# A change to a kernel

A Trainium2 kernel in raw Bass. Each change is traced through the code before it is run; then its result is given, and at the end why.

## The inputs

From the reference program:

~~~python
D_MODEL = 1024
BATCH = 1
SEQ = 512
DEPTH = 1
PLE_DIM = 256
ATTN_HEADS = 8
ATTN_HEAD_DIM = 64
ATTN_WIDTH = ATTN_HEADS * ATTN_HEAD_DIM
Q_BLOCK = 128
CONV_WIDTH = ATTN_WIDTH
CONV_K = 3
N_BRANCH = 2
PEER_HEADS = 8
PEER_NKEYS = 128
PEER_N_EXPERTS = PEER_NKEYS * PEER_NKEYS
PEER_QDIM = 256
PEER_HALF = PEER_QDIM // 2
PEER_TOPK = 16
TOKEN_CHUNK = 128
EPS = 1e-6
IN_SIZES = [ATTN_WIDTH, ATTN_WIDTH, ATTN_WIDTH, ATTN_HEADS,
            CONV_WIDTH, CONV_WIDTH, CONV_WIDTH, D_MODEL, D_MODEL]
IN_TOTAL = sum(IN_SIZES)
IN_SPLITS = np.cumsum(IN_SIZES)[:-1].tolist()
kernel_name = "fox_shortconv_peer_hybrid"
_drawn_inputs = setup_inputs
def setup_inputs(seed: int = 0) -> dict:
    key = jax.random.key(seed)
    ks = jax.random.split(key, 20)
    D = D_MODEL
    f32 = jnp.float32
    nrm = lambda k, shape, s: jax.random.normal(k, shape, f32) * s
    return {
        "x": nrm(ks[0], (BATCH, SEQ, D), 1.0),
        "p": nrm(ks[1], (DEPTH, BATCH, SEQ, PLE_DIM), 1.0),
        "g_mix": 1.0 + nrm(ks[2], (DEPTH, D), 0.02),
        "w_in": nrm(ks[3], (DEPTH, D, IN_TOTAL), D ** -0.5),
        "b_f": jax.random.uniform(ks[4], (DEPTH, ATTN_HEADS), f32, 1.0, 6.0),
        "conv_w": nrm(ks[5], (DEPTH, CONV_K, CONV_WIDTH), CONV_K ** -0.5),
        "w_branch": nrm(ks[6], (DEPTH, N_BRANCH, ATTN_WIDTH, D), ATTN_WIDTH ** -0.5),
        "w_out": nrm(ks[7], (DEPTH, D, D), D ** -0.5),
        "g_ffn": 1.0 + nrm(ks[8], (DEPTH, D), 0.02),
        "w_peer_q": nrm(ks[9], (DEPTH, D, PEER_HEADS, PEER_QDIM), D ** -0.5),
        "peer_k1": nrm(ks[10], (DEPTH, PEER_HEADS, PEER_NKEYS, PEER_HALF), PEER_HALF ** -0.5),
        "peer_k2": nrm(ks[11], (DEPTH, PEER_HEADS, PEER_NKEYS, PEER_HALF), PEER_HALF ** -0.5),
        "peer_u": nrm(ks[12], (DEPTH, PEER_N_EXPERTS, D), D ** -0.5),
        "peer_v": nrm(ks[13], (DEPTH, PEER_N_EXPERTS, D), PEER_HEADS ** -0.5),
        "g_ple": 1.0 + nrm(ks[14], (DEPTH, D), 0.02),
        "w_ple_gate": nrm(ks[15], (DEPTH, D, D), D ** -0.5),
        "w_ple_proj": nrm(ks[16], (DEPTH, PLE_DIM, D), PLE_DIM ** -0.5),
        "g_final": 1.0 + nrm(ks[17], (D,), 0.02),
    }
def setup_inputs(seed=0):
    import zlib
    import numpy as np
    out = dict(_drawn_inputs(seed))
    spreads = {}
    factors = {'g_ple': 42.925, 'g_final': 8.249}
    for name, (base, spread) in spreads.items():
        noise = np.random.default_rng([zlib.crc32(name.encode()), seed]).standard_normal(out[name].shape)
        drawn = base * np.exp(spread * noise) if base else spread * noise
        out[name] = __import__('jax').numpy.asarray(drawn.astype(out[name].dtype))
    for name, factor in factors.items():
        out[name] = (out[name] * factor).astype(out[name].dtype)
    return out
~~~

## The kernel

This version passes the check below. Parts that the changes do not touch are left out, as marked.

~~~python
from contextlib import ExitStack
import concourse.bass as bass
from concourse import mybir
F32 = mybir.dt.float32
F32R = mybir.dt.float32r
BF16 = mybir.dt.bfloat16
U32 = mybir.dt.uint32
ALU = mybir.AluOpType
ACT = mybir.ActivationFunctionType
AX = mybir.AxisListType
P = 128
T = 512
TT = T // P
D = 1024
DC = D // P
HEADS = 8
PAIRS = HEADS // 2
HD = 64
# ... lines 19 to 21 left out
PH = 8
NK = 128
TOPK = 16
HK = PH * TOPK
EPS = 1e-6
MASKED = -3.0e38
UW = 1024
# ... lines 29 to 34 left out
U_PQ = U_OUT + DC
N_PQ = 2 * PH
PLAIN_PQ = 3
U_DENSE = U_PQ + N_PQ
# ... lines 39 to 44 left out
LEAD = 4
# ... lines 46 to 49 left out
LAST = 4
RING = 8
TILE_ORDER = (1, 2, 3, 0)
BATCH = 16
# ... lines 54 to 56 left out
U_V0 = U_DENSE + NK
U_PLE = U_DENSE + 2 * NK
U_GATE = U_PLE + 3
N_UNITS = U_GATE + DC
END_ORDER = (1, 2, 0, 3)
RAW = 4
SL = 8
STEPS = [(half, i, 0, T) for half in range(2) for i in range(TT)]
STEPS[-1:] = [(1, TT - 1, 0, T // 2), (1, TT - 1, T // 2, T)]
# ... lines 66 to 70 left out
def pair_share(pair, s):
    start, n = sum(PAIR_CHUNKS[:pair]), PAIR_CHUNKS[pair]
    ahead = AHEAD if pair == 0 else 0
    def before(s):
        return start if s == 0 else start + ahead + (n - ahead) * s // (2 * TT)
    return range(before(s), before(s + 1))
GT = 32
CH = T // GT
ZERO = 1024
ZEROS = NK * DENSE // ZERO
# ... lines 81 to 89 stand in the diff
    return [k for k in range(HK) if BATCH // 2 + k * 7 // 8 == step]
def batch_at(step):
    return [b for b in range(BATCHES) if BATCH // 2 + 3 + BATCH * 7 // 8 * b == step]
def low_by_dve(n):
# ... lines 94 to 103 stand in the diff
A11, A12, A22, S1, S2, S3, S4 = range(7)
T1, T2, T3, T4 = range(4)
def paired(n):
    return U_DENSE + PAIR_U <= n < U_DENSE + PAIR_END
def pair_of(n):
    return (n - U_DENSE - PAIR_U) // 2
def highs_before(n):
    return sum(not paired(k) for k in range(n))
def kept_before(u):
    return sum(not paired(U_DENSE + k) for k in range(u))
def peer_block_kernel(nc, xT, pT, stream, w_f, b_f, conv_w, gains, keysT, gate_dram, gelu_dram, outT):
    ctx = ExitStack()
    with ctx:
        def sb(name, shape, dt, where=ctx):
            return where.enter_context(nc.sbuf_tensor(name, shape, dt))
        score_dram = nc.dram_tensor("score_dram", (NK, P, T), F32, kind="Internal").ap()
        gates = nc.dram_tensor("gates", (P, NK, DENSE), F32, kind="Internal").ap()
        def sem(name):
            return ctx.enter_context(nc.semaphore(name))
# ... lines 123 to 126 left out
        tokens.close()
        rows = sb("rows", [P, ROWS, D], F32)
        raw = sb("raw", [P, RAW, UW], F32)
        wh = sb("wh", [P, SL, UW], F32R)
        wl = sb("wl", [P, SL, UW], F32R)
        ones = sb("ones", [P, P], F32)
        mean_w = sb("mean_w", [P, 1], F32)
        eps = sb("eps", [P, 1], F32)
        factor = sb("factor", [P, TT], F32)
        ident = sb("ident", [P, P], F32)
        iota_nk = sb("iota_nk", [P, NK], F32)
# ... lines 138 to 144 stand in the diff
        attn_h = sb("attn_h", [P, CC, T], F32R, mix)
        attn_l = sb("attn_l", [P, CC, T], F32R, mix)
        conv_h = sb("conv_h", [P, CC, T], F32R, mix)
# ... lines 148 to 185 left out
        pick_w = sb("pick_w", [P, HK], F32)
        ssq2 = sb("ssq2", [P, TT], F32)
        std2 = sb("std2", [P, TT], F32)
# ... lines 189 to 196 stand in the diff
        zeros = sb("zeros", [P, ZERO], F32, rt)
        keys = sb("keys", [P, N_PQ, NK], F32, rt)
        qT = gout[:, 2:4, :]
# ... lines 200 to 206 stand in the diff
        plain.close()
        rs = ExitStack()
        cand = sb("cand", [P, PH, TOPK, TOPK], F32, rs)
        i12b = sb("i12b", [P, N_PQ, TOPK], BF16, rs)
        top = sb("top", [P, PH, TOPK], F32, rs)
        topj = sb("topj", [P, PH, TOPK], U32, rs)
# ... lines 213 to 219 left out
        rt.close()
# ... lines 221 to 231 left out
        sparse_sum = sb("sparse_sum", [P, D], F32, ex)
# ... lines 233 to 239 left out
        squares = sb("squares", [P, D], F32, pl)
# ... lines 241 to 244 left out
        pairs = [ctx.enter_context(nc.psum_tensor(f"pair{b}", [P, D], F32)) for b in range(4)]
        psum = [pairs[b // 2][:, b % 2 * T:(b % 2 + 1) * T] for b in range(8)]
# ... lines 247 to 253 left out
        unit_used = sem("unit_used")
        consts = sem("consts")
# ... lines 256 to 259 left out
        std_ready = sem("std_ready")
# ... lines 261 to 295 left out
        sc_out = sem("sc_out")
# ... lines 297 to 307 left out
        th_done = sem("th_done")
        tl_done = sem("tl_done")
        sums_ready = sem("sums_ready")
# ... lines 311 to 316 stand in the diff
        picks_in = [sem(f"picks_in{i}") for i in range(BATCHES)]
        rows_in = [sem(f"rows_in{i}") for i in range(ROWS)]
        pick_ready = sem("pick_ready")
# ... lines 320 to 341 left out
        std3_ready = sem("std3_ready")
# ... lines 343 to 353 left out
        wsplit = sem("wsplit")
# ... lines 355 to 367 left out
        def wait_low(eng, n):
            if paired(n):
                eng.wait_ge(pair_lo, 4 * pair_of(n) + 2)
            elif low_by_dve(n):
                eng.wait_ge(low_own, lows_before(n + 1, True))
            else:
                eng.wait_ge(lo_done, lows_before(n + 1, False))
        @block.sync
        def _(sp):
            def load_x(i):
                sp.dma_start(x[:, 2 * i:2 * i + 2, :], xT[2 * i:2 * i + 2].rearrange("c p t -> p c t")).then_inc(x_in[i], 16)
            def load_block(b):
                if b >= IN_BUFS:
                    sp.wait_ge(w_done, b - IN_BUFS + 1)
                elif b == 0:
                    sp.wait_ge(unit_used, U_DENSE + PAIR_END)
# ... lines 384 to 393 left out
            for n in range(N_UNITS):
                m = n - U_V0
# ... lines 396 to 406 left out
                elif U_PLE < n < U_GATE:
                    sp.dma_start(raw[:, n % RAW, :], stream[U_PLE + 5 * (n - U_PLE - 1)]).then_inc(raw_in[n % RAW], 16)
                elif n >= U_GATE:
                    half, kk = divmod(n - U_GATE, 4)
                    first = U_PLE + 5 * half + 1
                    part = stream[first:first + 4, :, 2 * P * kk:2 * P * (kk + 1)]
                    sp.dma_start(raw[:, n % RAW, :].rearrange("p (j w) -> p j w", j=4),
                                 part.rearrange("j p w -> p j w")).then_inc(raw_in[n % RAW], 16)
# ... lines 415 to 422 left out
            for i in range(4):
                sp.wait_ge(stored[i], 32)
        @block.gpsimd
        def _(pool):
            nc.gpsimd.memset(mean_w[:], 1.0 / D).then_inc(consts, 1)
            nc.gpsimd.memset(ones[:], 1.0).then_inc(consts, 1)
            nc.gpsimd.memset(eps[:], EPS).then_inc(consts, 1)
            nc.gpsimd.memset(ident[:], 0.0).then_inc(consts, 1)
            nc.gpsimd.memset(tri[:], 1.0).then_inc(consts, 1)
            nc.gpsimd.memset(mask[:], 0.0).then_inc(consts, 1)
            pool.wait_ge(consts, 6)
            nc.gpsimd.affine_select(out=ident[:], in_=ident[:], compare_op=ALU.not_equal, fill=1.0, base=0,
                                    pattern=[[-1, P]], channel_multiplier=1).then_inc(consts2, 1)
            nc.gpsimd.affine_select(out=tri[:], in_=tri[:], compare_op=ALU.is_ge, fill=0.0, base=0,
                                    pattern=[[1, T]], channel_multiplier=-1).then_inc(consts2, 1)
            nc.gpsimd.affine_select(out=mask[:], in_=mask[:], compare_op=ALU.is_ge, fill=MASKED, base=0,
                                    pattern=[[-1, P]], channel_multiplier=1).then_inc(consts2, 1)
            nc.gpsimd.iota(iota_nk[:], pattern=[[1, NK]], base=0, channel_multiplier=0,
# ... lines 441 to 447 stand in the diff
                    return
                pool.wait_ge(hi_done, n + 1)
# ... lines 450 to 455 stand in the diff
                    pool.wait_ge(zero_out, 16 * ZEROS)
                if i % TOPK == 0:
                    pool.wait_ge(gates_ready, PH * r + h + 1)
# ... lines 459 to 465 stand in the diff
            for n in range(U_PQ + SL - 1):
                low(n)
            pool.wait_ge(unit_used, U_PQ)
            nc.gpsimd.memset(zeros[:], 0.0).then_inc(zero_set, 1)
            for n in range(U_PQ + SL - 1, U_DENSE + SL):
                low(n)
            for u in range(POOL_U):
                low(U_DENSE + u + SL)
# ... lines 474 to 486 left out
            pool.wait_ge(unit_used, U_V0)
            for i in range(4):
                pool.wait_ge(score_kept[i], 16 * (NK // 4))
            for step in range(NK):
                if step >= 1:
                    pool.wait_ge(unit_used, U_V0 + step)
# ... lines 493 to 497 left out
        def _(pe):
# ... lines 499 to 502 left out
            def w(part, n, c):
                return part[:, n % SL, c * P:(c + 1) * P]
            def project(n, bank, c0=0, c1=DC):
# ... lines 506 to 509 left out
                if c1 == DC:
                    last.then_inc(unit_used, 1)
                return last
            def project_pair(n, bank, chunks_ready, before):
                wait_low(pe, n + 1)
                for c in range(DC):
                    pe.wait_ge(chunks_ready, before + c + 1)
                    for k in range(2):
                        last = three(psum[bank + k][:], w(wh, n + k, c), w(wl, n + k, c), hh[:, c, :], hl[:, c, :],
                                     c == 0, c == DC - 1)
                        if c == DC - 1:
                            last.then_inc(unit_used, 1)
# ... lines 522 to 532 left out
            def values(j, part, weights, first, last_part):
                for c in (2 * j, 2 * j + 1):
                    if part is hl:
                        pe.wait_ge(xl_ready, c + 1)
                    elif first:
# ... lines 538 to 544 left out
            for j in range(4):
# ... lines 546 to 553 left out
                values(j, hh, wl, False, True).then_inc(unit_used, 1)
# ... lines 555 to 623 left out
            for dc in range(DC):
# ... lines 625 to 639 left out
                last.then_inc(unit_used, 1)
# ... lines 641 to 646 left out
            def plain_query(n, c0, c1):
# ... lines 648 to 652 left out
                if c1 == DC:
                    last.then_inc(unit_used, 1)
            def score(n):
# ... lines 656 to 658 left out
                if n >= 2:
                    pe.wait_ge(sc_out, n - 1)
# ... lines 661 to 665 left out
            for n in range(N_PQ):
# ... lines 667 to 683 left out
            score(N_PQ - 1)
            def score_chunk(u, c, which):
                if c == 0 and which == 0:
                    if u < 2:
                        pe.wait_ge(pq_out, N_PQ)
                    elif u >= PAIR_END and u < PAIR_END + 2:
                        pe.wait_ge(part_added, 4 * (PAIR_N - 2 + u - PAIR_END) + 1)
                    else:
                        pe.wait_ge(early_done, kept_before(u - 1))
                    wait_low(pe, U_DENSE + u)
                weights, halves = ((wh, hh), (wh, hl), (wl, hh))[which]
                last = nc.tensor.matmul(psum[u % 2][:], w(weights, U_DENSE + u, c), halves[:, c, :],
# ... lines 696 to 706 stand in the diff
            def quarter(p, block, bank, bh, bl, start, stop):
                for c in range(KHALF):
                    at = 4 * (p % 2) * UW + (block * KHALF + c) * P
                    ah, al = wh_flat[:, at:at + P], wl_flat[:, at:at + P]
# ... lines 711 to 714 left out
            def tokens(k, j):
                at = (slice(None), slice(k * KHALF, (k + 1) * KHALF), slice(j * THALF, (j + 1) * THALF))
                return hh[at], hl[at]
            def product(p, block, bank, half, bh, bl):
                return quarter(p, block, psum[bank + p % 2][:, half * THALF:(half + 1) * THALF], bh, bl, True, True)
            def pair_products(p):
                pe.wait_ge(pair_lo, 4 * p + 1)
                if p < 2:
                    pe.wait_ge(early_done, kept_before(PAIR_U - 1 + p))
                else:
                    pe.wait_ge(part_kept, p - 1)
                product(p, A11, 6, 0, *tokens(0, 0)).then_inc(made, 1)
                if p >= 2:
                    pe.wait_ge(part_added, 4 * (p - 1))
                product(p, A12, 0, 0, *tokens(1, 0)).then_inc(made, 1)
                pe.wait_ge(pair_lo, 4 * p + 2)
                product(p, A22, 4, 1, th[:, T4], tl[:, T4]).then_inc(made, 1)
                pe.wait_ge(pair_lo, 4 * p + 3)
                product(p, S1, 2, 0, th[:, T1], tl[:, T1]).then_inc(made, 1)
                product(p, S2, 0, 1, th[:, T2], tl[:, T2]).then_inc(made, 1)
                pe.wait_ge(pair_lo, 4 * p + 4)
                product(p, S3, 2, 1, th[:, T3], tl[:, T3]).then_inc(made, 1)
                product(p, S4, 4, 0, *tokens(1, 1)).then_inc(unit_used, 2)
            for u in range(PAIR_U):
# ... lines 739 to 744 stand in the diff
                pair_products(p)
            for u in range(PAIR_END, NK):
                for c in range(DC):
                    for which in range(3):
                        score_chunk(u, c, which)
                if u == NK - TAIL_U + 1:
                    pe.wait_ge(part_added, 4 * PAIR_N)
                    turn_x(0, 2).then_inc(x_turned, 1)
                    turn_x(1, 1)
                elif u == NK - TAIL_U + 5:
                    pe.wait_ge(sum_copied, 1)
                    turn_x(2, 2)
            def block_values(b, tile):
                at = slice((tile - 1) * P, tile * P)
                for half in range(2):
                    cols = slice(half * T, (half + 1) * T)
# ... lines 761 to 773 stand in the diff
                for c in range(DC):
                    if c == 4 and right is not None:
                        pe.wait_ge(right3, right)
# ... lines 777 to 779 left out
            def turn2(i):
# ... lines 781 to 783 left out
                elif i == 0:
                    pe.wait_ge(wsplit, NK)
                turn(normed[i % 2], i % 2, turned2)
            for tile in range(1, TT):
                for b in range(NK - LAST, NK):
                    if tile == 1:
                        wait_low(pe, U_V0 + b)
                        pe.wait_ge(wsplit, b + 1)
                    last = block_values(b, tile)
                    if tile == TT - 1:
                        last.then_inc(unit_used, 1)
                    elif b == NK - 1:
# ... lines 796 to 801 left out
            def weights(part, n, parts, k, order):
                return part[:, n % SL, :].rearrange(order, j=4, k=parts)[:, k]
            def embedding(half, tile):
# ... lines 805 to 808 left out
                for k in range(2):
                    at = slice(k * T + tile * P, k * T + (tile + 1) * P)
                    n = U_PLE + 1 + half
                    last = three(bank, wh[:, U_PLE % SL, at], wl[:, U_PLE % SL, at],
# ... lines 813 to 823 left out
            def ple_gate(step):
                half, i, first, end = STEPS[step]
# ... lines 826 to 846 left out
            for step in range(len(STEPS)):
# ... lines 848 to 854 left out
        def _(act):
# ... lines 856 to 861 left out
            def next_high(n):
                if n + SL < N_UNITS:
                    act.wait_ge(unit_used, n + 1)
                    high(n + SL)
            def square(k, c):
                if c >= 2:
                    act.wait_ge(sq_used, DC * k + c - 1)
                nc.scalar.activation(psum[4 + c % 2], x[:, c, :], ACT.Square).then_inc(sq_ready, 1)
            def root(k):
                act.wait_ge(sum_ready, k + 1)
                nc.scalar.activation(factor[:], psum[6][:, 0:TT], ACT.Sqrt, bias=eps[:]).then_inc(std_ready, 1)
            def normed_high(k, c):
                act.wait_ge(hf_ready, DC * k + c + 1)
                nc.scalar.activation(hh[:, c, :], psum[4 + c % 2], ACT.Copy).then_inc(hh_ready, 1)
            def plain_high(k, high_part, c):
                nc.scalar.activation(high_part[:, c, :], x[:, c, :], ACT.Copy, scale=gain[:, k, c:c + 1]).then_inc(xh_ready, 1)
            act.wait_ge(consts, 6)
            nc.scalar.activation(spare[:, 0:1], eps[:], ACT.Sqrt)
            act.wait_ge(gain_in, 16)
            for i in range(2):
                act.wait_ge(x_in[i], 16)
                plain_high(0, hh, 2 * i)
                plain_high(0, hh, 2 * i + 1)
                if i == 0:
# ... lines 886 to 898 left out
            for c in range(DC):
                if c == 6:
                    act.wait_ge(unit_used, U_V + 4)
                    for tt in range(TT):
                        last = nc.scalar.activation(v_sb[:, tt, :], psum[tt][:], ACT.Copy, scale=factor[:, tt:tt + 1])
                    last.then_inc(v_out, 1)
                elif c % 2 == 0:
                    act.wait_ge(unit_used, U_V + c // 2 + 1)
# ... lines 907 to 915 left out
            nc.scalar.activation(fe[:], fa[:], ACT.Exp, scale=-1.0).then_inc(f_exp, 1)
            act.wait_ge(f_exp, 1)
            nc.scalar.activation(fa[:], fe[:], ACT.Ln, bias=ones[:, 0:1]).then_inc(f_ln, 1)
# ... lines 919 to 927 left out
            def mix_out(m):
                act.wait_ge(unit_used, U_MIX + m + 1)
# ... lines 930 to 937 left out
                scale = HD ** -0.5 if kind == "q" else 1.0
# ... lines 939 to 942 left out
                for e in range(2):
                    r = slice(HD * e, HD * (e + 1))
                    last = nc.scalar.activation(dst[r, pair % 2, e, :], psum[m % 3][r, :], ACT.Copy, scale=scale)
# ... lines 946 to 958 left out
            for pair in range(PAIRS):
                for s in range(2 * TT):
# ... lines 961 to 975 left out
                    nc.scalar.activation(probs[g % 3][:, 0:(qi + 1) * P], psum[3 + g % 2][:, 0:(qi + 1) * P], ACT.Exp,
                                         bias=nmax[:, g % 3:g % 3 + 1],
# ... lines 978 to 980 left out
            for dc in range(DC):
                b = 4 * (dc % 2)
                for k, buf in enumerate((sig_a, sig_c)):
                    act.wait_ge(unit_used, U_MERGE + 3 * dc + k + 1)
                    if dc >= 2:
                        act.wait_ge(mg_out, dc - 1)
                    elif dc == 0:
                        act.wait_ge(pv_done, 2 * TT * PAIRS)
                        act.wait_ge(mix_dve, by_dve(len(MIX)))
                    nc.scalar.activation(buf[:, dc % 2, :], psum[b + k][:], ACT.Sigmoid).then_inc(sig_done, 1)
# ... lines 991 to 993 left out
            for c in range(DC):
                if c == 0:
                    act.wait_ge(unit_used, U_OUT - 1)
                elif c == DC - 1:
                    next_high(U_OUT - 1)
                act.wait_ge(mg_out, c + 1)
                nc.scalar.activation(hh[:, c, :], merged[:, c, :], ACT.Copy).then_inc(mh_ready, 1)
            act.dma_start(keys[:], keysT).then_inc(keys_in, 16)
            nc.scalar.activation(spare[:, 0:1], eps[:], ACT.Sqrt)
            for c in range(DC):
                act.wait_ge(wo_out, c + 1)
                square(1, c)
                plain_high(1, xh, c)
                if c < DC - 1:
                    next_high(U_OUT + c)
            root(1)
            def score_out(n):
# ... lines 1011 to 1013 left out
                if n < PLAIN_PQ:
                    for tt in range(TT):
                        last = nc.scalar.activation(scores[:, n % 2, tt, :], psum[2 + n % 2][:, tt * NK:(tt + 1) * NK], ACT.Copy,
                                                    scale=factor[:, tt:tt + 1])
                    last.then_inc(sc_out, 1)
                    return
                nc.scalar.activation(scores[:, n % 2], psum[2 + n % 2][:].rearrange("p (t n) -> p t n", t=TT),
                                     ACT.Copy).then_inc(sc_out, 1)
            def query_out(n):
                act.wait_ge(unit_used, U_PQ + n + 1)
# ... lines 1024 to 1027 left out
            for c in range(DC):
# ... lines 1029 to 1031 left out
                elif c == 5:
# ... lines 1033 to 1036 left out
            for n in range(2, N_PQ):
# ... lines 1038 to 1040 left out
            score_out(N_PQ - 1)
            def scores_out(u):
                act.wait_ge(unit_used, U_DENSE + u + 1)
# ... lines 1044 to 1046 left out
                if u < PAIR_U - SL or u >= PAIR_END:
                    next_high(U_DENSE + u)
# ... lines 1049 to 1053 left out
            def pair_high(p, k):
                n = U_DENSE + PAIR_U + 2 * p
                base = 4 * (p % 2) * UW
                if k == 0:
                    act.wait_ge(unit_used, n - 4 if p == 0 else n - 2)
                    act.wait_ge(raw_in[n % RAW], 16 * (n // RAW + 1))
                    part, block = raw[:, n % RAW, :], A11
                elif k == 1:
                    act.wait_ge(raw_in[(n + 1) % RAW], 16 * ((n + 1) // RAW + 1))
                    part, block = raw[:, (n + 1) % RAW, KHALF * P:], A22
                else:
                    act.wait_ge(sums_ready, 2 * p + k - 1)
                    part, block = sums[:, 2 * (k - 2):2 * (k - 1), :].rearrange("p s w -> p (s w)"), S1 if k == 2 else S3
                at = base + block * KHALF * P
                width = KHALF * P if k == 1 else 2 * KHALF * P
                nc.scalar.activation(wh_flat[:, at:at + width], part, ACT.Copy).then_inc(pair_hi, 1)
            def copy_first(p):
                act.wait_ge(made, 6 * p + 1)
# ... lines 1072 to 1078 left out
            def high_of_next(p, k):
                if p + 1 < PAIR_N:
                    pair_high(p + 1, k)
                else:
                    act.wait_ge(unit_used, U_DENSE + PAIR_END - 2)
                    high(U_DENSE + PAIR_END + k)
            def pair_steps(p):
# ... lines 1086 to 1092 left out
                if p == PAIR_N - 1:
                    act.wait_ge(unit_used, U_DENSE + PAIR_END)
                    high(U_DENSE + PAIR_END + 4)
                    high(U_DENSE + PAIR_END + 5)
                    keep_pair(p)
                    high(U_DENSE + PAIR_END + 6)
                    high(U_DENSE + PAIR_END + 7)
            def token_quarter(k):
                act.wait_ge(t_ready, k + 1)
                which = (T1, T2, T4, T3)[k]
                nc.scalar.activation(th[:, which].rearrange("p c t -> p (c t)"), sums[:, 0:2, :].rearrange("p s w -> p (s w)"),
                                     ACT.Copy).then_inc(th_done, 1)
            def act_bank(b):
                return psum[6 + b % 2 if b < LEAD else b % 2][:, 0:DENSE]
            def gelu(b):
# ... lines 1108 to 1110 left out
                if b == LEAD:
                    act.wait_ge(early_done, kept_before(NK))
                elif 2 <= b < LEAD or b > LEAD + 1:
                    act.wait_ge(wsplit, b - 1)
                nc.scalar.activation(act_bank(b), score_in[:, b % IN_BUFS, :], ACT.Gelu).then_inc(gelu_done, 1)
            def high_act(b):
# ... lines 1117 to 1119 left out
                if b >= RING:
                    act.wait_ge(unit_used, U_V0 + b - RING + 1)
                nc.scalar.activation(act_h[:, b % RING, :], act_bank(b), ACT.Copy).then_inc(wcopy, 1)
            for u in range(NK):
                for r in range(TT):
                    if EXP_AT[r] == u:
                        act.wait_ge(top_ready, r + 1)
                        nc.scalar.activation(top[:], top[:], ACT.Exp).then_inc(gexp, 1)
                if not paired(U_DENSE + u):
                    scores_out(u)
                elif u % 2 == 0:
                    pair_steps(pair_of(U_DENSE + u))
                if T_AT <= u < T_AT + 4:
                    token_quarter(u - T_AT)
                if u == PAIR_U - 5:
                    pair_high(0, 0)
                    pair_high(0, 1)
                elif u == PAIR_U - 4:
# ... lines 1138 to 1143 left out
                if step >= -LEAD:
                    high_act(step + LEAD)
                if -LEAD - 2 <= step < -2:
                    gelu(step + LEAD + 2)
            gelu(LEAD)
            gelu(LEAD + 1)
            for step in range(NK):
                high_act(step + LEAD)
                gelu(step + LEAD + 2)
                for batch in batch_at(step):
                    act.wait_ge(picks_in[batch], 16 * BATCH)
                    part = slice(BATCH * batch, BATCH * (batch + 1))
                    nc.scalar.activation(picked[:, part], picked[:, part], ACT.Gelu).then_inc(pick_gelu, 1)
                if step < NK - SL:
                    next_high(U_V0 + step)
            def std_of(tile):
                if tile == 0:
                    act.wait_ge(row_added, HK)
                else:
                    act.wait_ge(x_copied, tile)
                    act.wait_ge(squared2, tile)
                nc.scalar.activation(squares[:], xt[tile], ACT.Square, accum_out=ssq2[:, tile:tile + 1]).then_inc(squared2, 1)
                act.wait_ge(squared2, tile + 1)
                nc.scalar.activation(std2[:, tile:tile + 1], ssq2[:, tile:tile + 1], ACT.Sqrt, bias=eps[:],
                                     scale=1.0 / D).then_inc(std2_ready, 1)
            def high2(i):
                cols = slice(END_ORDER[i] * P, (END_ORDER[i] + 1) * P)
                for half in range(2):
                    act.wait_ge(hf2_ready, 2 * i + half + 1)
                    nc.scalar.activation(hh[:, 4 * half:4 * (half + 1), cols],
# ... lines 1174 to 1180 left out
            for n in range(U_PLE - SL, U_PLE - LAST):
# ... lines 1182 to 1191 left out
            for n in range(U_PLE - LAST, U_PLE):
                next_high(n)
                if n < U_PLE - 1:
                    embeddings(1, [n - U_PLE + LAST + 1])
# ... lines 1196 to 1198 left out
                high(n + SL)
            def std3_of(i):
                act.wait_ge(squared3, TT + i + 1)
                nc.scalar.activation(std3[:, i:i + 1], ssq3[:, 1, i:i + 1], ACT.Sqrt, bias=bias3[:, i:i + 1],
                                     scale=1.0 / D).then_inc(std3_ready, 1)
            for step, (half, i, first, end) in enumerate(STEPS):
                nc.scalar.activation(spare[:, step:step + 1], eps[:], ACT.Sigmoid)
                act.wait_ge(gate_ready, step + 1)
                if step >= 2:
                    act.wait_ge(upd_ready, step - 1)
                nc.scalar.activation(sg[:, step % 2, 0:end - first], psum[6 + step % 2][:, 0:end - first], ACT.Sigmoid).then_inc(sg_ready, 1)
                if step == len(STEPS) - 1:
                    nc.scalar.activation(spare[:, step + 1:step + 2], eps[:], ACT.Sqrt)
# ... lines 1212 to 1218 stand in the diff
                    act.wait_ge(bias_ready, 1)
                    std3_of(0)
                    std3_of(1)
                elif step == TT + 2:
# ... lines 1223 to 1229 stand in the diff
        @block.vector
        def _(dve):
            chain = [0]
# ... lines 1233 to 1245 left out
            def norm(k):
                dve.wait_ge(std_ready, k + 1)
                link(nc.vector.reciprocal(factor[:], factor[:]))
                for tt in range(TT):
                    nc.vector.tensor_scalar(rstd[:, tt * P:(tt + 1) * P], ident[:], factor[:, tt:tt + 1], None,
# ... lines 1251 to 1300 left out
            def mix_out(m):
                kind, pair = MIX[m], (m - 2) // 5
                dve.wait_ge(unit_used, U_MIX + m + 1)
# ... lines 1304 to 1347 left out
            for dc in range(DC):
# ... lines 1349 to 1352 left out
                dve.wait_ge(unit_used, U_MERGE + 3 * dc + 3)
# ... lines 1354 to 1358 left out
            for dc in range(DC):
                dve.wait_ge(unit_used, U_OUT + dc + 1)
# ... lines 1361 to 1394 left out
            for n in range(N_PQ):
                dve.wait_ge(sc_out, n + 1)
                best([(scores[:, n % 2, tt, :], v12[:, tt, n, :], i12[:, tt, n, :]) for tt in range(TT)])
                dve.wait_ge(dve_own, chain[0])
                nc.vector.memset(gsum[:, 0, 0:1], 0.0).then_inc(sc_used, 1)
            for r, tt in enumerate(TILE_ORDER):
# ... lines 1401 to 1437 left out
                if tt == 0:
                    link(nc.vector.scalar_tensor_tensor(out=picked[:], in0=first, scalar=float(NK), in1=second, op0=ALU.mult, op1=ALU.add))
                    nc.vector.tensor_scalar(row_at[:], picked[:], float(NK * U_V0), None, ALU.add).then_inc(pick_ready, 1)
                    nc.vector.tensor_scalar(score_at[:], picked[:], float(T), token[:, 0:1], ALU.mult, ALU.add).then_inc(pick_ready, 1)
# ... lines 1442 to 1466 left out
            def low_act(b):
# ... lines 1468 to 1470 left out
                nc.vector.tensor_tensor(act_l[:, b % RING, :], act_bank(b), act_h[:, b % RING, :].bitcast(F32),
                                        ALU.subtract).then_inc(wsplit, 1)
# ... lines 1473 to 1500 left out
            def token_low(k):
                dve.wait_ge(th_done, k + 1)
                dve.wait_ge(t_ready, k + 1)
                which = (T1, T2, T4, T3)[k]
                nc.vector.tensor_tensor(tl[:, which], quarter_a, th[:, which].bitcast(F32), ALU.subtract).then_inc(tl_done, 1)
# ... lines 1506 to 1537 left out
            def pair_low(p, k):
                n, half = U_DENSE + PAIR_U + 2 * p, KHALF * P
                dve.wait_ge(pair_hi, 4 * p + k + 1)
                if k == 0:
                    part, block = raw[:, n % RAW, :], A11
                elif k == 1:
                    part, block = raw[:, (n + 1) % RAW, half:], A22
                else:
                    dve.wait_ge(sums_ready, 2 * p + k - 1)
                    part, block = sums[:, 2 * (k - 2):2 * (k - 1), :].rearrange("p s w -> p (s w)"), S1 if k == 2 else S3
                at = 4 * (p % 2) * UW + block * half
# ... lines 1549 to 1551 left out
            def add_parts(p):
# ... lines 1553 to 1557 left out
                dve.wait_ge(made, 6 * p + 5)
# ... lines 1559 to 1561 left out
                dve.wait_ge(made, 6 * p + 6)
# ... lines 1563 to 1566 left out
                dve.wait_ge(unit_used, U_DENSE + u + 2)
# ... lines 1568 to 1600 left out
            for step in range(NK):
                weigh(step + LEAD + 1)
                low_act(step + LEAD)
                for batch in batch_at(step):
                    dve.wait_ge(pick_gelu, batch + 1)
                    part = slice(BATCH * batch, BATCH * (batch + 1))
                    nc.vector.tensor_tensor(pick_w[:, part], picked[:, part], pick_g[:, part], ALU.mult).then_inc(pick_weight, 1)
# ... lines 1608 to 1612 left out
            def copy_x(tile):
                if tile == TT - 1:
                    dve.wait_ge(unit_used, U_PLE)
# ... lines 1616 to 1618 left out
            def scale2(i):
# ... lines 1620 to 1624 left out
                nc.vector.tensor_scalar(normed[i % 2], xt[tile], std2[:, tile:tile + 1], None, ALU.mult).then_inc(normed2, 1)
# ... lines 1626 to 1663 left out
            def scale3(i):
                dve.wait_ge(std3_ready, i + 1)
                nc.vector.reciprocal(std3[:, i:i + 1], std3[:, i:i + 1]).then_inc(rstd3_ready, 1)
                dve.wait_ge(rstd3_ready, i + 1)
                part = xt[END_ORDER[i]][:, 0:T] if i == TT - 1 else xt[END_ORDER[i]]
                nc.vector.tensor_scalar(part, part, std3[:, i:i + 1], None, ALU.mult).then_inc(left3, 1)
# ... lines 1670 to 1677 left out
            for step, (half, i, first, end) in enumerate(STEPS):
# ... lines 1679 to 1686 left out
                part = xt[tile][:, half * T + first:half * T + end]
                nc.vector.tensor_tensor(part, part, change, ALU.add).then_inc(x3_ready, 1)
                if step == TT - 1:
                    dve.wait_ge(squared3, TT)
                    nc.vector.tensor_scalar(bias3[:], ssq3[:, 0, :], 1.0 / D, EPS, ALU.mult, ALU.add).then_inc(bias_ready, 1)
# ... lines 1692 to 1698 left out
                elif step == TT + 3:
                    dve.wait_ge(squared3, step + 1)
                    nc.vector.scalar_tensor_tensor(out=bias3[:, i:i + 1], in0=ssq3[:, 1, i:i + 1], scalar=1.0 / D,
                                                   in1=bias3[:, i:i + 1], op0=ALU.mult, op1=ALU.add).then_inc(bias_ready, 1)
# ... lines 1703 to 1706 left out
def weight_stream(np, w_in, w_branch, w_out, w_peer_q, peer_u, peer_v, w_ple_gate, w_ple_proj):
# ... lines 1708 to 1713 left out
    at = dict.fromkeys(parts, 0)
# ... lines 1715 to 1734 left out
    for half in range(2):
# ... lines 1736 to 1763 left out
~~~

## The check

Each version is built for the chip and then run in the instruction-level simulator with its race detector on. The run must end, and the outputs must be finite and agree with the reference within bounds. A version can fail by a data race, a semaphore race, a deadlock, NaN or inf, wrong values, a read of memory that it has not written, or a refusal by the build. The simulator fills memory that was never written with NaN and refuses most reads of bytes that still belong to an earlier tile. The race detector takes semaphore waits and drains, with what follows from them, as order. Queue order serves between TensorE's matmuls and transposes, except in the row-tile case below; on another engine it does not order a compute instruction's write after an earlier compute instruction's read, whatever the distance. It also counts as data races, when nothing orders them, two engines on one PSUM bank and 32-partition quadrant, reads included; two matmuls from different row tiles of one tiling mode into one bank and quadrant; and two Pool instructions in which different Q7 cores both read or both write the same 16 partitions, the cores being counted from each operand's start partition. A wait on an engine's compute instruction covers its earlier compute instructions. Most reads of SBUF or PSUM bytes last written under another tensor's name are refused, padding included.

## Change 1, to the kernel above

~~~diff
--- before.py
+++ after.py
@@ -81,9 +81,7 @@
 HEAD_ORDER = [(0, 0), (0, 1), (0, 2), (0, 3), (1, 0), (0, 4), (1, 1), (0, 5), (1, 2), (0, 6)]
 HEAD_ORDER += [(2, 0), (1, 3), (0, 7), (2, 1), (1, 4), (2, 2), (1, 5), (2, 3), (1, 6), (2, 4), (1, 7), (2, 5), (2, 6), (2, 7)]
 def pace(i):
-    if i < 65:
-        return 6 + i * 4 // 13
-    return 26 + (i - 65) * 2 // 7 if i < 198 else 64 + (i - 198) * 4 // 13
+    return 4 * PACED_U + i * 8 // 7 if i < 196 else 4 * PAIR_U + (i - 196) * 13 // 12
 def picks_at(step):
     return [k for k in range(HK) if (k // 2 if k < BATCH else BATCH // 2 + (k - BATCH) * 7 // 8) == step]
 def rows_at(step):
@@ -94,10 +92,11 @@
     return n >= U_DENSE + POOL_U + SL
 def lows_before(n, by_dve):
     return sum(low_by_dve(k) == by_dve and not paired(k) for k in range(n))
-EXP_AT = (3, 19, 35, 51)
+EXP_AT = (5, 19, 35, 51)
 PAIR_U = 64
 PAIR_N = 28
 PAIR_END = PAIR_U + 2 * PAIR_N
+PACED_U = 8
 THALF = T // 2
 KHALF = DC // 2
 T_AT = 54
@@ -138,7 +137,6 @@
         iota_k = sb("iota_k", [P, TOPK], BF16)
         gain = sb("gain", [P, 4, DC], F32)
         rstd = sb("rstd", [P, T], F32)
-        token = sb("token", [P, P // 4], F32)
         mix = ExitStack()
         sq = sb("sq", [P, 2, T], F32, mix)
         hf = sb("hf", [P, 2, T], F32, mix)
@@ -189,8 +187,9 @@
         ssq3 = sb("ssq3", [P, 2, TT], F32)
         bias3 = sb("bias3", [P, TT], F32)
         std3 = sb("std3", [P, TT], F32)
-        last_sum = sb("last_sum", [P, 1], F32)
-        spare = sb("spare", [P, 2 * TT + 2], F32)
+        spare = sb("spare", [P, 2 * TT + 3], F32)
+        last_sum = spare[:, 2 * TT + 2:]
+        token = sb("token", [P, TT], F32)
         gate_at = sb("gate_at", [P, TT - 1, HK], U32)
         gate_val = sb("gate_val", [P, TT - 1, HK], F32)
         rt = ExitStack()
@@ -200,7 +199,7 @@
         scores = sb("scores", [P, 2, TT, NK], F32, rt)
         v12 = sb("v12", [P, TT, N_PQ, TOPK], F32, rt)
         i12 = sb("i12", [P, TT, N_PQ, TOPK], U32, rt)
-        gsum = sb("gsum", [P, 4, PH], F32, rt)
+        gsum = sb("gsum", [P, 8, PH], F32, rt)
         plain = ExitStack()
         xh = sb("xh", [P, DC, T], F32R, plain)
         xl = sb("xl", [P, DC, T], F32R, plain)
@@ -311,6 +310,7 @@
         pair_hi = sem("pair_hi")
         pair_lo = sem("pair_lo")
         made = sem("made")
+        quarter_done = sem("quarter_done")
         part_kept = sem("part_kept")
         part_added = sem("part_added")
         low_own = sem("low_own")
@@ -441,7 +441,7 @@
                            allow_small_or_imprecise_dtypes=True).then_inc(consts2, 1)
             nc.gpsimd.iota(iota_k[:], pattern=[[1, TOPK]], base=0, channel_multiplier=0,
                            allow_small_or_imprecise_dtypes=True).then_inc(consts2, 1)
-            nc.gpsimd.iota(token[:, 0:TT], pattern=[[P, TT]], base=0, channel_multiplier=1,
+            nc.gpsimd.iota(token[:], pattern=[[P, TT]], base=0, channel_multiplier=1,
                            allow_small_or_imprecise_dtypes=True).then_inc(consts2, 1)
             def low(n):
                 if low_by_dve(n):
@@ -450,6 +450,23 @@
                 nc.gpsimd.tensor_tensor(wl[:, n % SL, :], raw[:, n % RAW, :], wh[:, n % SL, :].bitcast(F32),
                                         ALU.subtract).then_inc(lo_done, 1)
             gate_list = gates.rearrange("b a t -> (b a t)").unsqueeze(1)
+            def wait_step(at):
+                if 4 * PAIR_U <= at < 4 * PAIR_U + 7 * PAIR_N:
+                    p, part = divmod(at - 4 * PAIR_U, 7)
+                    if part:
+                        pool.wait_ge(made, 6 * p + part)
+                    else:
+                        pool.wait_ge(unit_used, U_DENSE + PAIR_U + 2 * p)
+                    return
+                u, part = divmod(at, 4)
+                before = u - PACED_U
+                if u >= PAIR_U:
+                    u, part = divmod(at - 4 * PAIR_U - 7 * PAIR_N, 4)
+                    u, before = u + PAIR_END, PAIR_U - PACED_U + u
+                if part:
+                    pool.wait_ge(quarter_done, 3 * before + part)
+                else:
+                    pool.wait_ge(unit_used, U_DENSE + u)
             def scatter(i):
                 r, h = HEAD_ORDER[i // TOPK]
                 if i == 0:
@@ -459,7 +476,7 @@
                     if h > 0:
                         pool.wait_ge(scattered[r], 16 * TOPK * h)
                 if i == 0 or pace(i) > pace(i - 1):
-                    pool.wait_ge(unit_used, U_DENSE + pace(i))
+                    wait_step(pace(i))
                 k = TOPK * h + i % TOPK
                 nc.gpsimd.indirect_dma_start(gate_list, bass.IndirectOffsetOnAxis(ap=gate_at[:, r, k:k + 1], axis=0),
                                              gate_val[:, r, k:k + 1], None).then_inc(scattered[r], 16)
@@ -696,11 +713,12 @@
                                         start=c == 0 and which == 0, stop=c == DC - 1 and which == 2)
                 if c == DC - 1 and which == 2:
                     last.then_inc(unit_used, 1)
-            pe.wait_ge(sc_out, N_PQ)
+                elif c % 2 == 1 and which == 2 and (PACED_U <= u < PAIR_U or u >= PAIR_END):
+                    last.then_inc(quarter_done, 1)
             def turn_x(tile, pair):
                 for c in range(DC):
                     last = nc.tensor.matmul(pairs[pair][:, c * P:(c + 1) * P], x[:, c, tile * P:(tile + 1) * P], ident[:],
-                                            start=c % 4 == 0, stop=tile == 0 and c % 4 == 3)
+                                            start=c % 4 == 0, stop=tile == 0 and c % 4 == 3, is_transpose=True)
                 return last
             wh_flat = wh[:].rearrange("p s w -> p (s w)")
             wl_flat = wl[:].rearrange("p s w -> p (s w)")
@@ -739,6 +757,7 @@
                 for c in range(DC):
                     for which in range(3):
                         score_chunk(u, c, which)
+            pe.wait_ge(sc_out, N_PQ)
             pe.wait_ge(th_done, 4)
             pe.wait_ge(tl_done, 4)
             for p in range(PAIR_N):
@@ -761,13 +780,19 @@
                     last = three(pairs[tile][:, cols], act_h[:, b % RING, at], act_l[:, b % RING, at],
                                  wh[:, (U_V0 + b) % SL, cols], wl[:, (U_V0 + b) % SL, cols], False, b == NK - 1)
                 return last
-            for b in range(NK - LAST):
+            for b in range(2):
+                wait_low(pe, U_V0 + b)
+                pe.wait_ge(wsplit, b + 1)
+                for tile in range(1, TT - 1):
+                    block_values(b, tile)
+            pe.wait_ge(wsplit, LEAD)
+            turn_x(TT - 1, TT - 1)
+            for b in range(2):
+                block_values(b, TT - 1).then_inc(unit_used, 1)
+            for b in range(2, NK - LAST):
                 wait_low(pe, U_V0 + b)
                 pe.wait_ge(wsplit, b + 1)
                 for tile in range(1, TT):
-                    if b == 0 and tile == TT - 1:
-                        pe.wait_ge(wsplit, LEAD)
-                        turn_x(tile, tile)
                     last = block_values(b, tile)
                 last.then_inc(unit_used, 1)
             def turn(rows, pair, done, right=None):
@@ -1212,7 +1237,7 @@
                 act.wait_ge(x3_ready, step + 1)
                 if step >= 1:
                     act.wait_ge(squared3, step)
-                total = ssq3[:, half, i:i + 1] if step < len(STEPS) - 1 else last_sum[:]
+                total = ssq3[:, half, i:i + 1] if step < len(STEPS) - 1 else last_sum
                 nc.scalar.activation(squares[:, 0:end - first], xt[END_ORDER[i]][:, half * T + first:half * T + end], ACT.Square,
                                      accum_out=total).then_inc(squared3, 1)
                 if step == TT + 1:
@@ -1223,7 +1248,7 @@
                     std3_of(i)
             act.wait_ge(squared3, len(STEPS))
             act.wait_ge(bias_ready, 2)
-            nc.scalar.activation(std3[:, TT - 1:TT], last_sum[:], ACT.Sqrt, bias=bias3[:, TT - 1:TT], scale=1.0 / D).then_inc(std3_ready, 1)
+            nc.scalar.activation(std3[:, TT - 1:TT], last_sum, ACT.Sqrt, bias=bias3[:, TT - 1:TT], scale=1.0 / D).then_inc(std3_ready, 1)
             act.wait_ge(rstd3_ready, TT)
             right = xt[END_ORDER[TT - 1]][:, T:D]
             nc.scalar.activation(right, right, ACT.Copy, scale=std3[:, TT - 1:TT]).then_inc(right3, 1)
~~~

### Trace

1. Hunks in order.
- `pace`: positions in quarter units outside the pairs, using `PACED_U` and `PAIR_U`.
- `EXP_AT[0]` goes 3 to 5; `PACED_U = 8` is added.
- `token` [P, 32] leaves its place before `mix`. `last_sum` becomes a column of a wider `spare`, and `token` [P, TT] is allocated after `spare`.
- `gsum` grows from 4 to 8 rows.
- New semaphore `quarter_done`.
- The `iota` into `token` covers the whole new tensor.
- New `wait_step`, called in `scatter`.
- `score_chunk` increments `quarter_done`; `pe.wait_ge(sc_out, N_PQ)` moves after the u < 64 loop; `turn_x` gains `is_transpose=True`.
- The value loop is split: b = 0, 1 on tiles 1, 2, then `turn_x(3, 3)`, then tile 3.
- `last_sum[:]` becomes `last_sum`.

2. Pace. `HEAD_ORDER` has 10 + 14 = 24 entries, so i runs 0..383.
- i = 0 gives 32; i = 195 gives 32 + 222 = 254; i = 196 gives 256; i = 383 gives 256 + 202 = 458.
- At 32: u = 8, part 0, so `unit_used >= U_DENSE + 8`.
- At 254: u = 63, part 2, so `quarter_done >= 3 * 55 + 2 = 167`.
- Producers: `elif c % 2 == 1 and which == 2` fires for c = 1, 3, 5, three per unit from u = 8. Unit 63 supplies counts 166 to 168, so 167 is its second quarter.
- At 256..451: p = 0..27. `made` gets six per pair (A11, A12, A22, S1, S2, S3), so `6 * p + part` with part 1..6 is reachable.
- At 458: divmod(6, 4) = (1, 2). The right-hand side uses the old u, so u = 121, before = 57, and the wait is for 173. Units 8..63 and 120 supply 171, and unit 121's second quarter is 173. The counts agree.

3. Could `quarter_done` be a semaphore race? Only PE increments it, by one, from matmuls that the Trainium skill (TensorE page) says complete in program order. Only Pool waits, with rising values. It is sound.

4. Could the later last scatter (unit 121, formerly 120) stall the loads? SP's `load_block(0)` already waits for `U_DENSE + PAIR_END`, and any wait on `scattered` is in lines left out. No cycle shows in print, so this stays open and is not counted as a finding.

5. `EXP_AT` 5. ACT waits for `top_ready` two units later, after scores 3 and 4. Those need PE and lows for units below `U_DENSE + SL`, which Pool issues before any scatter. A later wait adds no visible cycle.

6. The moved `sc_out` wait. Scores sit in `psum[2 + n % 2]`. Units u < 64 write `psum[u % 2]`, banks 0 and 1, where u < 2 waits for `pq_out` and later units for `early_done`. Banks 2 and 3 are first rewritten by `product(p, S1, 2, ...)`, after the moved wait. Closed.

7. `turn_x` as a transpose. Output, x and `ident` are all F32, so the dtype passes uncast. `start=c % 4 == 0` clears each bank's bits once; the Trainium skill's PSUM page says an fp32 transpose does set the written bits on its outputs, so the following `block_values` with start False accumulate onto x. Legal.

8. The value loop. For b = 0, 1 the tiles 1 and 2 use banks 2..5, already holding turned x. `pairs[3]` is banks 6 and 7, which `act_bank` uses for b < 4; `pe.wait_ge(wsplit, LEAD)` stands before `turn_x(TT - 1, TT - 1)`, so DVE has read all four. Does the delay of `unit_used` block ACT? `high_act(b)` waits for `unit_used` only from b >= 8, so wsplit 4 arrives without it. The two increments come from tile 3, last for each block. Order holds.

9. `last_sum`. `STEPS` has 9 entries; `spare` writes reach column 9 (`step + 1` at step 8). `last_sum` is column 10 of 11. Disjoint. Same tensor name, written as accumulator before the Sqrt reads it after `squared3`. Closed. `gsum` only gains unused rows; the growth is 128 bytes against 128 removed.

10. `token`: who owns its bytes between write and read? The write is Pool's early `iota(token[:], ...)`, beside `consts2`. The last read is DVE's `token[:, 0:1]` in the `score_at` line at tile 0, last in `TILE_ORDER`, after the whole attention part. The old place was before `mix = ExitStack()`, so no `mix` tensor could share it. The new place is after `spare`, just before `rt`.

11. Is `mix` closed before that place? The close itself is left out, so space decides. Per partition: `raw` 16 KiB, `wh` and `wl` 32 each, x, hh and hl 16 each, total 128 KiB plus `rows`. `rt` has zeros 4, keys 8, scores 4, v12 4, i12 4, then xh and xl 32: 56 KiB. Together 184 KiB plus `rows`. The printed `mix` tensors alone are sq 4, hf 4, attn_h 8, attn_l 8, conv_h 8 = 32 KiB, giving 216, over the 208 KiB usable on the SBUF page. So `mix` must be closed before `rt`, and with nested stacks that means before the ctx tensors from `pick_w` on, which then reuse its bytes.

12. How far into `mix` does `token` fall? What lies between the old `mix` start and `rt` is bounded by 208 - 184 = 24 KiB less `rows` (at least 4 KiB). So `token` falls within the first 20 KiB: sq, hf, attn_h or attn_l. These are filled during attention, after the `iota`. Its neighbours (`pick_w`, `ssq2`, `std2`, `gate_at`) are all written late, and `spare`'s early writes are throwaway table warm-ups. `token` alone needs its early value kept. No later hunk rewrites it: the only printed `iota` into `token` is at the start.

13. Consequence: when DVE reads `token[:, 0:1]`, the bytes were last written under a mixing tensor's name, and the simulator refuses such a read. A race between the `iota` and the mixing write could be reported as well if nothing orders them; the ordering waits are among lines left out.

14. Weighing. The pacing, PSUM and value-loop changes close. The moved `token` rests on the inferred place of `mix.close()`, but the space sum leaves little room. The forecast is a refused read of `token`, with a write race as a lesser possibility.

Verdict before the run: it reads memory that it has not written, or goes out of bounds (chance of passing: 30 in 100).

### Result

The version read memory that it had not written, or went out of bounds.

~~~text
RuntimeError: Attempt to read data for sbuf tensor token (id: 63) accessed memory that's potentially conflicting with
  - attn_h (line 117, 
~~~

## Trying a fix

Steps 10 to 13 found this fault. The refused tensor is `token`, and the conflicting one is `attn_h`, inside the range that step 12 names; the message is cut there. The repair tried here gives `token` bytes that no `mix` tensor shares; `last_sum` and `spare` need no early value.

~~~diff
--- before.py
+++ after.py
@@ -138,4 +138,5 @@
         gain = sb("gain", [P, 4, DC], F32)
         rstd = sb("rstd", [P, T], F32)
+        token = sb("token", [P, TT], F32)
         mix = ExitStack()
         sq = sb("sq", [P, 2, T], F32, mix)
@@ -190,5 +191,4 @@
         spare = sb("spare", [P, 2 * TT + 3], F32)
         last_sum = spare[:, 2 * TT + 2:]
-        token = sb("token", [P, TT], F32)
         gate_at = sb("gate_at", [P, TT - 1, HK], U32)
         gate_val = sb("gate_val", [P, TT - 1, HK], F32)
~~~

`token` again lies below `mix` and keeps its bytes until the `score_at` read. At 16 bytes instead of 128, it leaves the total at `rt` as in the failing version, which did build, so the wider `gsum` should still fit. The `mix` tensors move up by a few bytes against the late ones. That small shift, and a fault in the pacing or the transposes that the refusal hid, are the remaining risks; a pass is likely. Chance of passing: 82 in 100.

The patched version passed the check.

The run confirms that `token` below `mix` builds and passes; the patched version was not run on a chip. The patch cures the fault and adds no wait. It gives up the late place of `token`, but keeps its [P, TT] shape. The forecast says that the `mix` tensors move up "against the late ones". `pick_w` to `spare` move up with them, so the shift is against `gate_at` and what follows it. No run tested the pacing or `turn_x` alone.

## Why change 1 failed

Rule, from the check: most reads of SBUF or PSUM bytes last written under another tensor's name are refused. In the original kernel `token` was allocated before `mix = ExitStack()`, so no mixing tensor shared its bytes.

A chip would be harmed: `score_at` adds `token[:, 0:1]` to `picked * T`, and attention values there would give wrong offsets. Not run.

The trace in hindsight. Steps 10 to 13 decided it and hold where the result tests them: it falls in step 12's list "sq, hf, attn_h or attn_l". Recounted: pace 254 and 458, waits 167 and 173, and 184 + 32 = 216 KiB.

Step 11 rests on left-out lines: the close of `mix`, and the sizes of x, hh, hl and CC. The printed `tokens.close()` before `rows` also leaves open whether `rows` adds to the sum, as steps 11 and 12 assume. The message settles that the new place of `token` shares bytes with `attn_h`. Step 9 sets the 128 bytes of `gsum`'s growth against the 128 of the old `token`, but leaves out the 16 bytes that the new `token` takes. Step 4's doubt about `scattered` is answered: the patched version keeps the pacing and its run ended. Step 13's possible write race was not reported; the patched version cannot have it, since `token` is allocated before `mix`.

To carry over. When a change moves an allocation past the opening of a scoped stack, compare the tensor's first write and last read with the life of the tensors whose freed space it may take; a value must not sit there if one of those tensors is written between the value's last write and a read of it.
